# A change to a kernel

A Trainium2 kernel in Tile. Each change is traced through the code before it is run; then its result is given, and at the end why.

## The inputs

From the reference program:

~~~python
D_MODEL = 1024
BATCH = 1
SEQ = 512
DEPTH = 2
N_META = 16
MLA_HEADS = 8
Q_LORA = 384
KV_LORA = 256
QK_NOPE = 64
QK_ROPE = 32
V_HEAD = 64
ROPE_THETA = 10000.0
Q_BLOCK = 128
HG_HEADS = 4
HG_KDIM = 128
HG_VDIM = 128
HG_CHUNK = 64
D_FF = 2816
EPS = 1e-6
NEG_BIG = -1e30
F_MIN = 1e-20
MLA_WIDTH = MLA_HEADS * V_HEAD
HG_FWIDTH = HG_HEADS * HG_KDIM
HG_WIDTH = HG_HEADS * HG_VDIM
IN_SPLITS = (Q_LORA, KV_LORA, QK_ROPE, HG_FWIDTH, HG_FWIDTH, HG_WIDTH, HG_WIDTH, D_MODEL, D_MODEL)
D_IN = sum(IN_SPLITS)
DEPTH_2 = 1
SSM_WIDTH = D_MODEL // 2
SSM_GROUP = 16
SSM_GROUPS = SSM_WIDTH // SSM_GROUP
SSM_STATE = 64
N_HEADS = 8
HEAD_DIM = 64
ATTN_WIDTH = N_HEADS * HEAD_DIM
KV_DIM = HEAD_DIM
IDX_HEADS = 4
IDX_DIM = 64
INDEX_TOPK = 256
N_BRANCH = 2
D_FF_2 = -(-8 * D_MODEL // (3 * 256)) * 256
RMS_EPS = 1e-6
DT_MIN = 1e-3
DT_MAX = 1e-1
IN_SIZES = (SSM_WIDTH, ATTN_WIDTH, KV_DIM, KV_DIM, IDX_HEADS * IDX_DIM, IDX_DIM, IDX_HEADS, N_BRANCH * D_MODEL)
def setup_inputs(seed=0):
    out = dict(first_inputs(seed))
    for name, value in second_inputs(seed + 1).items():
        if name != "x":
            out[name + "_2"] = value
    return out
def setup_inputs(seed=0):
    import zlib
    import numpy as np
    out = dict(_drawn_inputs(seed))
    spreads = {}
    factors = {'ffn1_norm': 3.308,
     'mix_norm': 3.058,
     'q_norm': 8.0,
     'kv_norm': 8.0,
     'hg_lb_raw': 2.827,
     'hg_norm': 4.759,
     'ffn2_norm': 3.972,
     'norm1_g_2': 4.723,
     'A_re_2': 64.0,
     'A_im_2': 36.392,
     'log_dt_2': 36.976,
     'B_re_2': 51.296,
     'B_im_2': 51.168,
     'C_re_2': 51.352,
     'C_im_2': 51.816,
     'b_glu_2': 44.317,
     'q_norm_g_2': 8.0,
     'k_norm_g_2': 8.0,
     'idx_k_norm_g_2': 7.672,
     'norm2_g_2': 3.569}
    for name, (base, spread) in spreads.items():
        noise = np.random.default_rng([zlib.crc32(name.encode()), seed]).standard_normal(out[name].shape)
        drawn = base * np.exp(spread * noise) if base else spread * noise
        out[name] = __import__('jax').numpy.asarray(drawn.astype(out[name].dtype))
    for name, factor in factors.items():
        out[name] = (out[name] * factor).astype(out[name].dtype)
    return out
~~~

## The kernel

This version passes the check below. Parts that the changes do not touch are left out, as marked.

~~~python
import math
import numpy as np
import concourse.bass as bass
import concourse.tile as tile
from concourse import mybir
F32 = mybir.dt.float32
F32R = mybir.dt.float32r
U8 = mybir.dt.uint8
AF = mybir.ActivationFunctionType
OP = mybir.AluOpType
PSUM = bass.MemoryType.PSUM
D = 1024
# ... lines 13 to 119 left out
def pack(a):
# ... lines 121 to 134 left out
    def states(t):
        t = t.reshape(16, 128, -1)
        return t.transpose(1, 0, 2)
    ldt = np.repeat(a["log_dt_2"][0][:, None], 64, axis=1)
    out["s5a"] = np.stack([states(t)[:, :, 0] for t in (a["A_re_2"][0], a["A_im_2"][0], ldt)], axis=1)
    out["s5b"] = np.stack([states(t) for t in (a["B_re_2"][0], a["B_im_2"][0],
                                               a["C_re_2"][0].transpose(0, 2, 1), a["C_im_2"][0].transpose(0, 2, 1))], axis=1)
    out["s5d"] = a["D_skip_2"][0].reshape(32, 16).T
    out["lb"] = a["hg_lb_raw"].reshape(DEPTH, HG_HEADS, 128).transpose(2, 0, 1)
    out.update(constants())
    return {k: np.ascontiguousarray(v) for k, v in out.items()}
def constants():
    c = {}
    pos = np.concatenate([META + np.arange(SEQ), np.arange(META)]).astype(np.float32)
    inv = np.float32(10000.0) ** (-np.arange(16, dtype=np.float32) / np.float32(16))
    ang = pos[None, :] * inv[:, None]
    cos, sin = np.cos(ang).astype(np.float32), np.sin(ang).astype(np.float32)
    c["rope"] = np.concatenate([np.ones((64, L), np.float32), cos, cos, -sin, sin], axis=0)
    i = np.arange(128)
    tri = np.where(i[None, :] <= i[:, None], 0.0, NEG).astype(np.float32)
    c["mask"] = np.concatenate([np.zeros((128, 384), np.float32), tri, np.zeros((128, META), np.float32)], axis=1)
    c["ident"] = np.eye(128, dtype=np.float32)
    lm = [(i[:, None] // (2 * h) == i[None, :] // (2 * h)) & (i[:, None] % (2 * h) < h) & (i[None, :] % (2 * h) >= h)
          for h in LEVELS] + [i[:, None] == i[None, :]]
    c["lmask"] = np.stack(lm, axis=1).astype(np.float32)
    reset = np.ones((128, L), np.float32)
    reset[:, ::128] = 0.0
    c["reset"] = reset
    row = np.concatenate([np.arange(8)[::-1], 1 + np.arange(8), np.arange(8), np.arange(64), np.arange(64) > 0])
    c["steps"] = np.broadcast_to(row.astype(np.float32), (128, len(row)))
    half = np.arange(128) // 64
    c["halves"] = (half[:, None] == half[None, :]).astype(np.float32)
    return c
PLAIN = (AF.Copy, AF.Identity, AF.Square, AF.Relu, AF.Abs)
class Scalar:
    def __init__(self, tc):
        self.tc, self.e, self.last = tc, tc.nc.scalar, None
    def chain(self, i):
        i = i.ins
        if self.last is not None:
            self.tc.add_manual_dep(i, self.last.name, mybir.DependencyInfo(mybir.DependencyClass.NoSync, mybir.DependencyReason.DATA),
                                   reason="tables")
        self.last = i
    def activation(self, out, in_, func, **kw):
        i = self.e.activation(out, in_, func, **kw)
        if func not in PLAIN:
            self.chain(i)
    def preload_act_table_set(self, name):
        self.chain(self.e.preload_act_table_set(name))
class Item:
    __slots__ = ("cost", "chunks", "fn")
    def __init__(self, cost, fn, chunks=()):
        self.cost, self.fn, self.chunks = cost, fn, tuple(chunks)
def weave(*lists):
    totals = [max(sum(i.cost for i in x), 1e-9) for x in lists]
    at, done, out = [0] * len(lists), [0.0] * len(lists), []
    while True:
        live = [n for n in range(len(lists)) if at[n] < len(lists[n])]
        if not live:
            return out
        n = min(live, key=lambda n: (done[n] + 0.5 * lists[n][at[n]].cost) / totals[n])
        it = lists[n][at[n]]
        at[n] += 1
        done[n] += it.cost
        out.append(it)
class Kernel:
    N_SLOT = 74
    H = 4
    RAW = 3
    def __init__(self, ctx, tc, ins, out):
        self.tc, self.nc, self.ins, self.out = tc, tc.nc, ins, out
        self.sc = Scalar(tc)
        self.slots = ctx.enter_context(tc.tile_pool(name="slots", bufs=1))
        self.cst = ctx.enter_context(tc.tile_pool(name="cst", bufs=1))
        self.wp = ctx.enter_context(tc.tile_pool(name="wp", bufs=1))
        self.small = ctx.enter_context(tc.tile_pool(name="small", bufs=4))
        self.dram = ctx.enter_context(tc.tile_pool(name="dram", bufs=1, space=bass.MemoryType.DRAM))
        psum = ctx.enter_context(tc.tile_pool(name="psum", bufs=1, space=PSUM))
        self.psum, self.banks = psum, 0
        self.free_slots = list(range(self.N_SLOT))
        self.peak = 0
        self.uid = 0
        self.prog = []
# ... lines 218 to 224 stand in the diff
            self.peak, self.peak_at = self.N_SLOT - len(self.free_slots), name
        self.uid += 1
        t = self.slots.tile([128, n], dt, tag=f"s{i}", name=f"{name}_{self.uid}")
        self.slot_of = getattr(self, "slot_of", {})
        self.slot_of[id(t)] = (i, t)
        return t
    def free(self, *ts):
        for t in ts:
            i, _ = self.slot_of.pop(id(t))
            self.free_slots.append(i)
    def add(self, cost, fn, chunks=()):
        self.prog.append(Item(cost, fn, chunks))
    def run(self):
        order = [c for it in self.prog for c in it.chunks]
        self.split_of = {}
        raws = {}
        n_dma = n_split = used = 0
        def dma(i):
            idx, nk, m, _ = CHUNKS[order[i]]
            t = self.wp.tile([128, 1024], F32, tag=f"raw{i % self.RAW}", name=f"raw_{i}")
            self.nc.sync.dma_start(t[:, :nk * m], self.ins["w"][idx, :, :nk * m])
            raws[i] = t
        def split(i):
            _, nk, m, _ = CHUNKS[order[i]]
            n = nk * m
            t = raws.pop(i)
            hi = self.wp.tile([128, 1024], F32R, tag=f"hi{i % self.H}", name=f"whi_{i}")
            lo = self.wp.tile([128, 1024], F32R, tag=f"lo{i % self.H}", name=f"wlo_{i}")
            self.sc.activation(hi[:, :n], t[:, :n], AF.Copy)
            e = self.nc.vector if i % 3 == 0 else self.nc.gpsimd
            e.tensor_tensor(lo[:, :n], t[:, :n], hi[:, :n].bitcast(F32), op=OP.subtract)
            self.split_of[order[i]] = (hi[:, :n].rearrange("p (k m) -> p k m", k=nk),
                                       lo[:, :n].rearrange("p (k m) -> p k m", k=nk))
        def ahead(top):
            nonlocal n_dma, n_split
            while n_split < min(top, len(order)):
                split(n_split)
                n_split += 1
                if n_dma < len(order):
                    dma(n_dma)
                    n_dma += 1
        def load():
            nonlocal n_dma
            dma(n_dma)
            n_dma += 1
        load()
        self.setup(load)
        while n_dma < self.RAW:
            load()
        ahead(1)
        for it in self.prog:
            if it.chunks:
                ahead(used + self.H)
                used += len(it.chunks)
            it.fn()
    def mm3(self, ps, w, x, k, wk, cols, start, stop, m=128):
        hi, lo = w
        xh, xl = x
        mm = self.nc.tensor.matmul
        for p, (c0, c1) in zip(ps, cols):
            mm(p, hi[:, wk, :m], xh[k][:, c0:c1], start=start, stop=False)
            mm(p, hi[:, wk, :m], xl[k][:, c0:c1], start=False, stop=False)
            mm(p, lo[:, wk, :m], xh[k][:, c0:c1], start=False, stop=stop)
    def accum(self, n):
        cols = [(0, 264), (264, 528)] if n == L else [(0, n)]
        return [self.bank()[:, :c1 - c0] for c0, c1 in cols], cols
    def fl(self, x):
        return x.bitcast(F32)
    def split_x(self, src, n, name, scale=None, lo="gpsimd"):
        nc = self.nc
        h, l = self.alloc(name + "h", F32R), self.alloc(name + "l", F32R)
        if scale is None:
            self.sc.activation(h[:, :n], src[:, :n], AF.Copy)
            getattr(nc, lo).tensor_tensor(l[:, :n], src[:, :n], self.fl(h[:, :n]), op=OP.subtract)
        else:
            self.sc.activation(h[:, :n], src[:, :n], AF.Copy, scale=scale)
            nc.vector.scalar_tensor_tensor(l[:, :n], src[:, :n], scale, self.fl(h[:, :n]), op0=OP.mult, op1=OP.subtract)
        return h, l
    def ln_exp(self):
        self.sc.preload_act_table_set("natural_log_exp_and_others")
# ... lines 305 to 307 left out
    def rms_factor(self, srcs, n, width, name, over=None):
# ... lines 309 to 313 left out
        for c0, c1 in segs:
            p = self.bank()[:, :c1 - c0]
# ... lines 316 to 430 left out
    def dense(self, name, n, evac, st, nk=KT, k0=0, m=128, x=None, done=None, chunk=True):
# ... lines 432 to 434 left out
        for i, (a, b) in enumerate(segs):
            at = {}
            for ka in range(0, nk, step):
                def fn(a=a, b=b, at=at, ks=range(ka, min(ka + step, nk)), last=i == len(segs) - 1):
                    if ks[0] == 0:
                        at["ps"] = self.bank()[:m, :b - a]
# ... lines 441 to 463 left out
    def attention(self, units, geom, q, k, bias, sc, values, put):
        nc = self.nc
        U = {}
        def s_pass(u):
# ... lines 468 to 472 left out
            ps = self.bank()
            if nb:
                nc.tensor.matmul(ps[:n, :wr], qa, ka[:, 0:wr], start=True, stop=True)
            if meta:
                pm = ps[:n, wr:w] if w <= 512 else self.bank()[:n, :META]
# ... lines 478 to 490 left out
        def t_pass(u):
# ... lines 492 to 494 left out
            ps = self.bank()
# ... lines 496 to 499 left out
            if meta:
                pm = ps[:META, 128 * nb:128 * nb + n] if nb < 4 else self.bank()[:META, :n]
# ... lines 502 to 513 left out
        def o_pass(u):
# ... lines 515 to 517 left out
            bk = self.bank()[:n, :64]
# ... lines 519 to 538 left out
    def meta_tile(self, name):
        return self.small.tile([META, 128], F32, name=name, bufs=2)
    def o_turn(self, o, om, n):
        nc = self.nc
        ot = self.alloc("ot")
        ps = self.bank()
        for qt in range(4):
            nc.tensor.transpose(ps[:, 128 * qt:128 * qt + 128], o[:, 128 * qt:128 * qt + 128], self.ident)
        self.sc.activation(ot[:, :SEQ], ps, AF.Copy)
        if n == L:
            pm = self.bank()
# ... lines 550 to 620 left out
    def mixer(self, l, st, nxt):
# ... lines 622 to 664 left out
        def values():
# ... lines 666 to 668 left out
            for b in range(5):
                c0, nt = (128 * b, 128) if b < 4 else (SEQ, META)
                bk = self.bank()[:nt, :512]
# ... lines 672 to 705 left out
        def att_items(j):
# ... lines 707 to 717 left out
            def finish():
# ... lines 719 to 726 left out
            return items + [Item(0.6, finish)]
# ... lines 728 to 732 left out
        def hg_items(j):
# ... lines 734 to 755 left out
            def trans(src, key, real):
                t = self.alloc(key, n=SEQ)
                self.uid += 1
                tm = self.small.tile([META, 128], F32, name=key + "m", bufs=2)
                ps = self.bank()
# ... lines 761 to 763 left out
                pm = self.bank() if real == 4 else ps[:, 384:512]
# ... lines 765 to 791 left out
            def states():
                kt, km = X.pop("kt")
                vt, vm = X["vt"]
                bk7 = self.bank()
                nc.tensor.matmul(bk7[:, 384:512], km, vm, start=True, stop=True)
                for c in range(3):
                    nc.tensor.matmul(bk7[:, 128 * c:128 * c + 128], kt[:, 128 * c:128 * c + 128],
                                     vt[:, 128 * c:128 * c + 128], start=True, stop=True)
                s = self.alloc("st", n=SEQ)
                nc.vector.tensor_copy(s[:, :128], bk7[:, 384:512])
                for c in range(3):
                    nc.vector.scalar_tensor_tensor(s[:, 128 * c + 128:128 * c + 256], s[:, 128 * c:128 * c + 128], X["eb"][:, c:c + 1],
                                                   bk7[:, 128 * c:128 * c + 128], op0=OP.mult, op1=OP.add)
                self.free(kt)
                X["s"] = s
                a = self.alloc("A", n=SEQ)
                nc.gpsimd.memset(a[:, :SEQ], 0.0)
                X["a"] = a
                if l == 0:
                    am = self.small.tile([META, META], F32, name="am")
                    nc.gpsimd.memset(am, 0.0)
                    X["am"] = am
# ... lines 814 to 827 left out
            def take(i, lhs, rhs):
                ps = self.bank()
# ... lines 830 to 854 left out
                if meta:
                    m = META // 2 if h else META
                    pm = (ps[:META, 256:256 + m] if h else self.bank()[:META, :m])
# ... lines 858 to 869 left out
            def out():
                a, s, qh = X.pop("a"), X.pop("s"), X.pop("qh")
                vt, vm = X.pop("vt")
                bk7 = self.bank()
# ... lines 874 to 879 left out
                if l == 0:
                    pm = self.bank()
# ... lines 882 to 895 left out
            items = [Item(1.0, start), Item(0.8, v_tok), Item(1.5, lambda: (el(0), state_in())), Item(1.5, lambda: el(1)),
                     Item(0.7, k_tok), Item(1.0, states)]
# ... lines 898 to 909 left out
        gates = self.gate_items(str(l), nq, S, st)
        for j in range(4):
            nextd = qk_items(j + 1) + hg_dense(j + 1) if j < 3 else gates
# ... lines 913 to 919 left out
            if j == 3:
                cut = len(gates) - len(gates) // 4
                self.prog += weave(att_items(j) + [Item(0.0, lambda: self.free(*S.pop("v")))], hg_items(j), gates[:cut])
                self.prog += [Item(0.0, lambda: (self.split_y(S, "ya", "ot", nq), self.split_y(S, "yb", "y", nq)))] + gates[cut:]
            else:
                self.prog += weave(att_items(j), hg_items(j), nextd)
# ... lines 926 to 938 left out
    def s5_setup_items(self):
# ... lines 940 to 1070 left out
        def w_in_turn(qr, ri):
            t = X.pop("wi")
            ps = self.bank()
# ... lines 1074 to 1084 left out
        def within(qr):
# ... lines 1086 to 1088 left out
            ps = [self.bank(), self.bank()]
# ... lines 1090 to 1097 left out
            for g in range(2):
                kv = ks[g][:16, :512].rearrange("q (i s p) -> q i s p", i=4, s=8)
                nc.vector.tensor_copy(ks[g][:16, :512], ps[g][:16, :512])
                w = self.small.tile([16, 4, 16], F32, name="dsk", bufs=2)
# ... lines 1102 to 1149 left out
    def block_2(self, st, nxt):
# ... lines 1151 to 1155 left out
        def residual():
# ... lines 1157 to 1171 left out
        def vw_turn():
            e = S.pop("vw")
            ps = self.bank()
# ... lines 1175 to 1181 left out
        def score(qt, h):
# ... lines 1183 to 1185 left out
            ps = self.bank()[:, :w]
# ... lines 1187 to 1211 left out
        def att(qt):
            def q(h):
                return S[f"q.{h // 2}"][64 * (h % 2):64 * (h % 2) + 64]
            def k(h):
                return S["kk" if h % 2 else "kk_"][64 * (h % 2):64 * (h % 2) + 64]
            return self.attention([(h, qt) for h in range(8)], lambda qt: (128 * qt, 128, qt + 1, False), q, k, bias, 64 ** -0.5,
                                  lambda b, h: S["vt"][:, 68 * b:68 * b + 64], put)
        def finish():
# ... lines 1220 to 1244 left out
        def load_out(q):
            for ri in range(2):
                load(("wo", ri, q), dr["wo"][:, ri, 4 * q:4 * q + 4], 4)
            for i in (2 * q, 2 * q + 1):
                t = S["T", i] = self.alloc("T")
                for j in range(8):
                    o = 16 * (7 - j)
                    nc.sync.dma_start(t[16 * j:16 * j + 16, :n].rearrange("q (g c) -> q g c", g=4), dr["k"][:, 4 * i:4 * i + 4, o:o + 128])
        def states(hf):
            pr, pi = self.bank(), self.bank()
            for i in range(8):
                ti = 8 * hf + i
                for g in range(2):
                    G = 2 * ti + g
                    for ri, ps in enumerate((pr, pi)):
                        w = S["win", ri, ti // 4][:, 128 * (ti % 4) + 64 * g:128 * (ti % 4) + 64 * g + 64]
                        nc.tensor.matmul(ps[64 * g:64 * g + 64, 64 * i:64 * i + 64], w, S["U", G // 8][:, 64 * (G % 8):64 * (G % 8) + 64],
                                         start=True, stop=True)
            c, s, m8 = (S.pop(("rot", i, hf)) for i in range(3))
            a, b, d, e = (self.alloc("vr") for _ in range(4))
            f = slice(0, n)
            nc.vector.tensor_tensor(a[:, f], pr, c[:, f], op=mul)
            nc.vector.tensor_tensor(d[:, f], pr, s[:, f], op=mul)
            nc.vector.tensor_tensor(b[:, f], pi, s[:, f], op=mul)
            nc.vector.tensor_tensor(e[:, f], pi, c[:, f], op=mul)
            nc.gpsimd.tensor_tensor(a[:, f], a[:, f], b[:, f], op=add)
            nc.gpsimd.tensor_tensor(e[:, f], e[:, f], d[:, f], op=sub)
            nc.vector.tensor_tensor_scan(b[:, f], m8[:, f], a[:, f], 0.0, op0=mul, op1=add)
            nc.vector.tensor_tensor_scan(d[:, f], m8[:, f], e[:, f], 0.0, op0=mul, op1=add)
            def v(t):
                return t[:, :n].rearrange("p (i c) -> p i c", c=64)
            t = self.alloc("vr")
            nc.vector.tensor_tensor(a[:, f], c[:, f], b[:, f], op=mul)
            nc.gpsimd.tensor_tensor(t[:, f], s[:, f], d[:, f], op=mul)
            nc.vector.tensor_tensor(e[:, f], s[:, f], b[:, f], op=mul)
            nc.vector.tensor_tensor(d[:, f], c[:, f], d[:, f], op=mul)
            nc.vector.tensor_tensor(v(b)[:, :, 1:64], v(a)[:, :, 0:63], v(t)[:, :, 0:63], op=sub)
            nc.gpsimd.tensor_tensor(v(m8)[:, :, 1:64], v(e)[:, :, 0:63], v(d)[:, :, 0:63], op=add)
            nc.gpsimd.memset(v(b)[:, :, 0:1], 0.0)
            nc.gpsimd.memset(v(m8)[:, :, 0:1], 0.0)
            S["sr", hf], S["si", hf] = b, m8
            self.free(a, c, d, e, s, t, *[S.pop(("win", ri, qr)) for ri in range(2) for qr in (2 * hf, 2 * hf + 1)])
        def y_out(q):
            hf = q // 2
            ps = self.bank(), self.bank()
            for g in range(8):
                G = 8 * q + g
                ti, row = G // 2, slice(64 * (G % 2), 64 * (G % 2) + 64)
                o = ps[g % 2][:, 64 * (g // 2):64 * (g // 2) + 64]
                T = S["T", G // 4][:, 128 * (G % 4):128 * (G % 4) + 128]
                nc.tensor.matmul(o, T, S["U", q][:, 64 * g:64 * g + 64], start=True, stop=False)
                for ri, k in enumerate(("sr", "si")):
                    w = S["wo", ri, q][row, 128 * (ti % 4):128 * (ti % 4) + 128]
                    nc.tensor.matmul(o, w, S[k, hf][row, 64 * (ti % 8):64 * (ti % 8) + 64], start=False, stop=ri == 1)
            e = self.alloc("y")
            for g in range(2):
                nc.vector.tensor_copy(e[:, :n].rearrange("p (i g c) -> p i g c", g=2, c=64)[:, :, g, :],
                                      ps[g][:, :256].rearrange("p (i c) -> p i c", c=64))
            self.free(S.pop(("wo", 0, q)), S.pop(("wo", 1, q)), S.pop(("T", 2 * q)), S.pop(("T", 2 * q + 1)), S.pop(("U", q)))
            if q % 2:
                self.free(S.pop(("sr", hf)), S.pop(("si", hf)))
            dst = dr["y"].rearrange("(g q) (j c) -> j q g c", q=16, j=8)
            for j in range(8):
                nc.sync.dma_start(dst[j, :, 8 * q:8 * q + 8], e[16 * j:16 * j + 16, :n].rearrange("q (g c) -> q g c", g=8))
            self.free(e)
            y = S["yf", q] = self.alloc("yf")
            nc.sync.dma_start(y[:, :n], dr["y"][128 * q:128 * q + 128])
        def gelu():
            S["yg"], hs, ls = [], [], []
            for q in range(4):
                y, t = S.pop(("yf", q)), self.alloc("yg")
                self.sc.activation(t[:, :n].rearrange("p (c j) -> p c j", j=8), y[:, :n].rearrange("p (j c) -> p c j", j=8),
                                     AF.Gelu_apprx_tanh)
                hh, ll = self.split_x(t, n, "yg")
                S["yg"].append(t)
                hs.append(hh)
                ls.append(ll)
                self.free(y)
            S["ygs"] = (hs, ls)
            S["ya"] = ([], [])
        def glu(m):
            def evac(bk, a, b):
                z = self.alloc("z")
                self.sc.activation(z[:, :n], bk, AF.Sigmoid, bias=self.gain("b_glu_2", 0, m))
                nc.vector.tensor_tensor(z[:, :n], z[:, :n], S["yg"][m][:, :n], op=mul)
                hh, ll = self.split_x(z, n, "ya")
                S["ya"][0].append(hh)
                S["ya"][1].append(ll)
                self.free(z)
            def done():
                if m == 3:
                    hs, ls = S.pop("ygs")
                    self.free(*hs, *ls, *S.pop("yg"))
            return self.dense(f"glu2.{m // 2}", n, evac, st, nk=4, k0=4 * (m % 2), x=lambda: S["ygs"], done=done, chunk=m % 2 == 0)
        def proj(name, key, m=128, done=None, steps=None):
            return self.dense(name, n, self.times_r(S, st, key, m, steps), st, m=m, done=done)
        def norm_item(m):
            return Item(0.9, lambda: head_norm(f"q.{m}", "q2"))
        def scores(qt):
            return [Item(0.4 * qt, lambda h=h: score(qt, h)) for h in range(4)]
        def tops(qt):
            return [Item(1.0 * (qt + 1), lambda i=i: top(qt, i, i + 2)) for i in range(0, TOPK // 8, 2)]
        def item(fn, cost=0.1):
            return Item(cost, fn)
        P = self.prog
        for m in range(4):
            P += proj(f"u2.{m}", f"u.{m}", steps=8)
            P.append(item(lambda m=m: u_out(m)))
# ... lines 1353 to 1374 stand in the diff
        self.consts_now()
        def const(name, shape, dt=F32, src=None):
            t = self.cst.tile(shape, dt, name=name)
            nc.sync.dma_start(t, self.ins[src or name])
            return t
        self.gains = const("gains", [128, NG])
        self.h = []
        for k in range(KT):
            t = self.alloc(f"h{k}")
            nc.sync.dma_start(t, self.ins["x"][:, k, :])
            self.h.append(t)
            if k in (2, 5):
                more()
        self.lbr = const("lb", [128, DEPTH, HG_HEADS])
    def setup_late(self):
        nc = self.nc
        def const(name, shape, dt=F32):
            t = self.cst.tile(shape, dt, name=name)
            nc.sync.dma_start(t, self.ins[name])
            return t
        self.mask = const("mask", [128, L])
        self.rope, self.reset = self.alloc("rope"), self.alloc("reset")
        nc.sync.dma_start(self.rope, self.ins["rope"])
        nc.sync.dma_start(self.reset, self.ins["reset"])
        self.ident = const("ident", [128, 128])
        self.halves = const("halves", [128, 128])
        self.lmask = self.cst.tile([128, len(LEVELS) + 1, 128], U8, name="lmask")
        for i in range(2):
            t = self.alloc("lm")
            v = t[:, :512].rearrange("p (i c) -> p i c", i=4)
            nc.sync.dma_start(v, self.ins["lmask"][:, 4 * i:4 * i + 4])
            nc.vector.tensor_copy(self.lmask[:, 4 * i:4 * i + 4], v)
            self.free(t)
    def lower_bounds(self):
        nc = self.nc
        raw = self.lbr
        sm = self.cst.tile([128, 4, HG_HEADS], F32, name="lbw")
        mx, e0, e1 = sm[:, 0], sm[:, 1], sm[:, 2]
        nc.vector.tensor_tensor(mx, raw[:, 0], raw[:, 1], op=OP.max)
        nc.vector.tensor_tensor(e0, raw[:, 0], mx, op=OP.subtract)
        nc.vector.tensor_tensor(e1, raw[:, 1], mx, op=OP.subtract)
        self.sc.activation(sm[:, 1:3], sm[:, 1:3], AF.Exp)
        nc.vector.tensor_tensor(mx, e0, e1, op=OP.add)
        nc.vector.reciprocal(mx, mx)
        nc.vector.tensor_tensor(sm[:, 1:3], sm[:, 1:3], sm[:, 0:1].to_broadcast([128, 2, HG_HEADS]), op=OP.mult)
        nc.vector.tensor_tensor(sm[:, 3], e0, e1, op=OP.add)
        self.lb1 = self.cst.tile([128, HG_HEADS], F32, name="lb1")
        self.olb = self.cst.tile([128, HG_HEADS], F32, name="olb")
        nc.vector.tensor_tensor(self.lb1, sm[:, 3], e0, op=OP.subtract)
        nc.vector.tensor_scalar(self.olb, self.lb1, -1.0, 1.0, op0=OP.mult, op1=OP.add)
    def consts_now(self):
        nc = self.nc
        self.ones = self.cst.tile([128, 128], F32, name="ones")
        nc.gpsimd.memset(self.ones, 1.0)
        self.eps = self.cst.tile([128, 1], F32, name="eps")
        nc.gpsimd.memset(self.eps, EPS)
    def build(self):
        nc = self.nc
        def begin(gname, l, n):
            st = {"xh": [], "xl": []}
            def nxt(m):
                self.prep(m, n, gname, l, st)
            return st, nxt
        st, nxt = begin("ffn1_norm", 0, L)
        def first(nxt=nxt):
            for m in range(KT):
                nxt(m)
        self.add(0.0, first)
        late = Item(0.0, lambda: (self.setup_late(), self.lower_bounds()))
        for l in range(DEPTH):
            n2 = L if l == 0 else SEQ
            st_m, nxt_m = begin("mix_norm", l, L)
            at = len(self.prog)
            self.ffn(f"a{l}", L, st, 0.5, nxt_m)
            if l == 0:
                ffn = self.prog[at:]
                self.prog[at:] = ffn[:2] + weave([late] + self.s5_setup_items(), ffn[2:-7]) + ffn[-7:]
            st_f, nxt_f = begin("ffn2_norm", l, n2)
            self.mixer(l, st_m, nxt_f)
            if l == DEPTH - 1:
# ... lines 1455 to 1483 left out
~~~

## The check

Each version is built for the chip and then run in the instruction-level simulator with its race detector on. The run must end, and the outputs must be finite and agree with the reference within bounds. A version can fail by a data race, a semaphore race, a deadlock, NaN or inf, wrong values, a read of memory that it has not written, or a refusal by the build. The simulator fills memory that was never written with NaN and refuses most reads of bytes that still belong to an earlier tile. Tile gives a tile its slot at its first write; tiles of one tag take their slots in the order in which the code first writes them, while other ready work may be reordered; a deadlock over slots is found when the kernel is built.

## Change 1, to the kernel above

~~~diff
--- before.py
+++ after.py
@@ -218,7 +218,7 @@
     def bank(self):
         self.uid += 1
         self.banks += 1
-        return self.psum.tile([128, 512], F32, tag=f"bank{self.banks % 8}", bufs=1, name=f"bank_{self.uid}")
+        return self.psum.tile([128, 512], F32, tag="bank", bufs=8, name=f"bank_{self.uid}")
     def alloc(self, name, dt=F32, n=L):
         i = self.free_slots.pop(0)
         if self.N_SLOT - len(self.free_slots) > self.peak:
@@ -1353,22 +1353,24 @@
             if m == 1:
                 P += proj("kk2", "kk") + [item(kk_norm), item(lambda: load_in(0))]
         P += proj("vw2", "vw", 68) + [item(vw_turn)] + proj("qi2.0", "qi.0") + proj("qi2.1", "qi.1") + [item(lambda: load_in(1))]
-        P += [x for qt in (3, 2, 1) for x in scores(qt)]
         q_items = []
         for m in range(4):
             q_items += proj(f"q2.{m}", f"q.{m}")
             if m:
                 q_items.append(norm_item(m - 1))
         q_items.append(norm_item(3))
-        b = [item(lambda: load_out(0)), item(lambda: states(0), 5.0), item(lambda: load_out(1)), item(lambda: states(1), 5.0)]
-        for q in range(4):
-            b += [item(lambda q=q: y_out(q), 5.0)] + ([item(lambda q=q: load_out(q + 2))] if q < 2 else [])
-        P += b + [item(residual)] + q_items + weave(att(0), tops(1)) + weave(tops(2), att(1)) + weave(tops(3), att(2)) + att(3) + [item(finish, 1.0)]
+        def inner(q):
+            return [item(lambda: y_out(q), 5.0)] + ([item(lambda: load_out(q + 2))] if q < 2 else [])
         gates = self.gate_items("2", n, S, st)
+        per = len(gates) // 16
         c = [item(gelu, 1.0)]
         for m in range(4):
             c += glu(m)
-        P += weave(gates[:len(gates) // 2], c) + gates[len(gates) // 2:]
+        P += weave(q_items, [x for qt in (1, 2, 3) for x in scores(qt)],
+                   [item(lambda: load_out(0)), item(lambda: states(0), 5.0), item(lambda: load_out(1)), item(lambda: states(1), 5.0)])
+        P += weave(gates[:6 * per], [item(residual)] + tops(1) + tops(2), inner(0) + inner(1) + inner(2) + inner(3), att(0))
+        P += weave(gates[6 * per:12 * per], tops(3), att(1) + att(2), c)
+        P += weave(att(3) + [item(finish, 1.0)], gates[12 * per:])
         self.merge("2", n, S, st, nxt)
     def setup(self, more):
         nc = self.nc
~~~

### Trace

1. The diff, in order.
 - `bank()`: tags `bank0`..`bank7` with `bufs=1` become one tag `bank` with `bufs=8`, for all PSUM tiles.
 - The score items for qt 3, 2, 1 leave their place after `load_in(1)`.
 - `b` goes; `inner(q)` replaces its `y_out`/`load_out(q+2)` pairs.
 - `per = len(gates) // 16` cuts the gates at 6 and 12 output blocks.
 - New order: q_items with scores (1, 2, 3) and `states`; then gates 0-5 with residual, tops(1), tops(2), inner, att(0); then gates 6-11 with tops(3), att(1), att(2), `c`; then att(3)+finish with gates 12-15. Touched: slots `s{i}`, weight tags `hi/lo{i%4}`, PSUM banks, the Scalar chain.

2. PSUM space. A tile is 512 fp32 = 2048 bytes, one bank; eight of them give 16 KiB, the whole of PSUM per partition. Before the change it was 8 tags times 1 buffer, the same total, so the space fits exactly.

3. Does one tag break lifetimes? Before, tile k could be written only after tile k-8 was released. Now tile k needs any of eight slots free. A dense bank held over items, such as `at["ps"] = self.bank()[:m, :b - a]`, no longer blocks just because seven others were taken meanwhile. Live banks in a weave: one per open dense list, at most two lists (gates and glu), plus two in `states` or `y_out` and a few in attention. `y_out` evacuates both within its item, and so does `states`. The count visible stays under eight. The attention evacuation lines are left out.

4. The cost of one tag is a total order of first writes. Could a bank be queued behind one whose matmul waits for weights, while those weights wait for a later bank? Weights: `ahead(used + self.H)` with H = 4. An item whose chunk is u splits up to u+3, into the tag of chunk u-1. First trip: `ahead(1)` splits chunk 0, then used=0 splits 1, 2 and 3. Middle: used=10 splits 13, tag 1, the tag of chunk 9. If chunk 9 still has readers later in the code, that split waits while other ready work goes on. A cycle needs the reader of chunk u-1 to depend on chunk u+3.

5. The only place with a chunk held over two dense groups next to another dense list is `glu`: `chunk=m % 2 == 0`, so glu 0 and 1 share a chunk, and 2 and 3 share one. It is woven with gates 6-11. The cost formula in `dense` is left out; taking cost proportional to nk, with a gate about 5 and a glu (nk=4) about 2.5, `c` totals about 11 with gelu 1. Fractions: glu0 .09 to .32, glu1 to .55, glu2 to .77, glu3 to 1. Six gates start at 0, .17, .33, .5, .67, .83. Chunks: gate6 = g, glu0 = g+1, gate7 = g+2, gate8 = g+3, gate9 = g+4, then glu2 = g+5. Chunk g+5 takes the tag of g+1, and glu2 comes after glu1 in its own list, so glu1's bank was already opened. For the second pair: glu2 = g+5, gate10 = g+6, gate11 = g+7; chunk g+9 belongs past this weave. No bank is opened by glu1 or glu3 behind a gate that needs the shared chunk's slot. The old weave had eight gates against the same `c`, so more chunks passed per glu pair; the new one is looser. This closes on the estimate, not on the hidden cost line.

6. Other weaves with weights: q_items is the only dense list in the first; gates the only dense list in the second and fourth. Each consumes chunks serially. `order` is built from the final `self.prog`, so the DMA order follows the new item order.

7. Are S5 data produced before use? `load_out(0)`, `states(0)`, `load_out(1)`, `states(1)` keep their list order; `weave` never reorders within a list. The first weave ends before `inner(0)`. `states(1)` writes `S["sr",1]`, which `y_out(2)` and `y_out(3)` read. `inner(0)` adds `load_out(2)` and `inner(1)` adds `load_out(3)`, both before `y_out(2)`. `lambda: y_out(q)` captures the parameter q of its own call, so late binding does not bite. `gelu` reads `yf` 0-3, made by all four `y_out`, in the previous weave.

8. Top-k and attention. Scores 1, 2, 3 end in the first weave; tops(1) and tops(2) end in the second, before att(1) and att(2); tops(3) ends in the third, before att(3). att(0) had no scores and ran beside tops(1) before too. q heads and `norm_item(3)` finish in the first weave. `load_in`, `vw_turn` and the qi projections stand ahead of it. `finish` comes after att(3) in its list.

9. Gate cuts. Two branches of 1024 give 16 blocks of 128, so `per` is the item count of one block if all have the same steps; n=512 is one segment. Slices [:6per], [6per:12per] and [12per:] cover the whole list. A dense group is not cut between weaves, and even if one were, order would stand.

10. Activation tables. `Gelu_apprx_tanh` and `Sigmoid` now mix with the attention's functions. The printed gelu and glu have no preload, so table loads follow the activations; the Trainium skill's page "ScalarE: Activation LUTs" says a compiler pass puts a load before each activation that needs one. The chain is in code order, as are the bank first writes, so they do not oppose each other. The cost is time.

11. Residual. It now runs after q_items and beside the first gates. In its weave its cost is 0.1 against a list of 8·2+8·3+0.1 = 40.1, key 0.0012, so it comes at the very front. Its body is left out; q_items read the projection inputs in `st`, and nothing printed ties them to it.

12. Slots. `free_slots.pop(0)` fails on an empty list of 74. q.0-q.3 now live beside U, win and rot, while scores fill later than before. Gate results of 12 blocks and more stand beside att(3). How many slots a gate result takes is in left-out lines, so the total cannot be formed. This remains the largest open risk, refused at build if met.

13. PSUM groups: `y_out` alternates banks and each start/stop group finishes before the next in that bank; the reads cover columns 0-255, all written. `states` writes 512 columns over both partition halves before reading.

14. Forecast: no printed line gives a race, stale read or cycle. The riskiest new access is the shared glu chunk under the single ordered bank tag, closed by the position count in step 5 and glu2 following glu1. The hidden slot peak leaves some doubt. A pass is expected.

Verdict before the run: it passes the check (chance of passing: 77 in 100).

### Result

The version passed the check.

## Why change 1 passed

A near version deadlocked:

~~~text
DeadlockException: Deadlock detected!
Tile bank_2580_26619 (needed by I-26620, InstMatmult from kernel.py::475) is waiting for a slot of tag 'bank7' of pool 'psum' (bufs=1); all of that tag's slots are held by bank_2567_26543.
Tile whi_413_26576 (needed by I-26578, InstActivation from kernel.py::179) is waiting for a slot of tag 'hi1' of pool 'wp' (bufs=1); all of that tag's slots are held by whi_409_26276.
Tile raw_416_26580 (needed by I-26581, InstDMACopy from kernel.py::245) is waiting for a slot of tag 'raw2' of pool 'wp' (bufs=1); all of that tag's slots are held by raw_413_26346.
[cut]
~~~

From that version to this one:

~~~diff
--- before.py
+++ after.py
@@ -219,5 +219,5 @@
         self.uid += 1
         self.banks += 1
-        return self.psum.tile([128, 512], F32, tag=f"bank{self.banks % 8}", bufs=1, name=f"bank_{self.uid}")
+        return self.psum.tile([128, 512], F32, tag="bank", bufs=8, name=f"bank_{self.uid}")
     def alloc(self, name, dt=F32, n=L):
         i = self.free_slots.pop(0)
~~~

Eight live banks are allowed either way. What changed is which of them a new tile may take. The place most likely to break is the interleaving of attention with dense groups, such as `weave(gates[6 * per:12 * per], tops(3), att(1) + att(2), c)`: a dense accumulator `at["ps"]` stays open over several items while attention passes take banks.

The near version has the tag `f"bank{self.banks % 8}"` with `bufs=1`, so a tile must wait for the tile eight calls back, even if other banks are free. Its message shows that: `bank_2580_26619`, wanted by the matmul at kernel.py::475 (by the printed line marks, the `ps[:n, :wr]` matmul of `s_pass`), waits for `bank7`, held by `bank_2567_26543`. Beside it `whi_413_26576` waits for `hi1`, held by `whi_409_26276`, and a raw load waits for `raw2`. Chunks 413 and 409 are four apart, the ring of `H = 4`. The holder is likely an open dense accumulator; the rest of the cycle is cut.

With `tag="bank", bufs=8` a request takes any released bank, so one long-lived accumulator no longer blocks the tile eight calls later. The rule that tiles wait for slots of their tag comes from the message and the text of the check. The weight ring is unchanged.

On a chip. No chip run of this version is shown, and a pass in the simulator leaves that open.

The trace in hindsight. The forecast was right. Step 3 decided it: a long-held bank "no longer blocks just because seven others were taken meanwhile". The near run confirms it. 

Step 5 compared gates with `c` alone and called the new weave "looser"; it did not weigh that `att(1) + att(2)` now takes banks inside the same weave, the kind of requester the message names. Its chunk positions rest on the hidden cost line of `dense`. Steps 3, 9, 11 and 12 also rested partly on left-out lines: attention evacuation, segments, the residual body and slot use. The pass settles the slot peak of step 12 and the weight order of step 5 for this build; it gives no numbers for either.

To carry over. When a change interleaves long-open accumulators with passes that take many short-lived banks, check whether bank tags rotate with one buffer each or share one tag, since rotation makes a tile wait for one particular holder.
